# A change to a kernel

A Trainium2 kernel in Tile for eight cores. Each change is traced through the code before it is run; then its result is given, and at the end why.

## The inputs

From the reference program:

~~~python
D_MODEL = 2048
BATCH = 1
SEQ = 256
DEPTH = 1
N_META = 16
HEAD_DIM = 128
Q_BLOCK = 128
ROPE_THETA = 10000.0
EPS = 1e-6
NEG = -1e30
A_HEADS = 8
A_WIDTH = A_HEADS * HEAD_DIM
A_KV_RANK = 512
IDX_HEADS = 16
IDX_DIM = 64
TOPK_MAX = 256
B_HEADS = 8
B_WIDTH = B_HEADS * HEAD_DIM
N_GROUPS = 4
EXPERTS_PER_GROUP = 4
N_EXPERTS = N_GROUPS * EXPERTS_PER_GROUP
TOP_K_IN_GROUP = 2
D_FF_EXPERT = 512
IN_SPLITS = (A_WIDTH, A_KV_RANK, IDX_HEADS * IDX_DIM, IDX_DIM, IDX_HEADS,
             B_WIDTH, B_WIDTH, B_WIDTH, B_HEADS, D_MODEL, D_MODEL)
IN_WIDTH = (A_WIDTH + A_KV_RANK + IDX_HEADS * IDX_DIM + IDX_DIM + IDX_HEADS
            + 3 * B_WIDTH + B_HEADS + 2 * D_MODEL)
kernel_name = 'hybrid_dsa_fox_hier_moe'
_drawn_inputs = setup_float32
def setup_float32(seed: int = 0) -> dict:
    key = jax.random.key(0)
    ks = jax.random.split(key, 24)
    f32 = jnp.float32
    def nrm(k, shape, scale):
        return jax.random.normal(k, shape, f32) * scale
    def gain(k, shape):
        return 1.0 + 0.05 * jax.random.normal(k, shape, f32)
    return {
        'x': nrm(ks[0], (BATCH, SEQ, D_MODEL), 1.0),
        'meta_tokens': nrm(ks[1], (N_META, D_MODEL), 1.0),
        'g_mix': gain(ks[2], (DEPTH, D_MODEL)),
        'w_in': nrm(ks[3], (DEPTH, D_MODEL, IN_WIDTH), D_MODEL ** -0.5),
        'g_kv': gain(ks[4], (DEPTH, A_KV_RANK)),
        'w_kv_up': nrm(ks[5], (DEPTH, A_KV_RANK, 2 * A_WIDTH), A_KV_RANK ** -0.5),
        'g_idx_k': gain(ks[6], (DEPTH, IDX_DIM)),
        'b_f': 3.0 + nrm(ks[7], (DEPTH, B_HEADS), 0.5),
        'w_branch_a': nrm(ks[8], (DEPTH, A_WIDTH, D_MODEL), A_WIDTH ** -0.5),
        'w_branch_b': nrm(ks[9], (DEPTH, B_WIDTH, D_MODEL), B_WIDTH ** -0.5),
        'w_out': nrm(ks[10], (DEPTH, D_MODEL, D_MODEL), D_MODEL ** -0.5),
        'g_ffn': gain(ks[11], (DEPTH, D_MODEL)),
        'w_group': nrm(ks[12], (DEPTH, D_MODEL, N_GROUPS), D_MODEL ** -0.5),
        'b_group': nrm(ks[13], (DEPTH, N_GROUPS), 0.01),
        'w_expert': nrm(ks[14], (DEPTH, D_MODEL, N_EXPERTS), D_MODEL ** -0.5),
        'b_expert': nrm(ks[15], (DEPTH, N_EXPERTS), 0.01),
        'w_gate_e': nrm(ks[16], (DEPTH, N_EXPERTS, D_MODEL, D_FF_EXPERT), D_MODEL ** -0.5),
        'w_up_e': nrm(ks[17], (DEPTH, N_EXPERTS, D_MODEL, D_FF_EXPERT), D_MODEL ** -0.5),
        'w_down_e': nrm(ks[18], (DEPTH, N_EXPERTS, D_FF_EXPERT, D_MODEL), D_FF_EXPERT ** -0.5),
        'g_final': gain(ks[19], (D_MODEL,)),
    }
def setup_float32(seed=0):
    import zlib
    import numpy as np
    out = dict(_drawn_inputs(seed))
    spreads = {}
    factors = {'b_group': 3.516, 'b_expert': 17.9}
    for name, (base, spread) in spreads.items():
        noise = np.random.default_rng([zlib.crc32(name.encode()), seed]).standard_normal(out[name].shape)
        drawn = base * np.exp(spread * noise) if base else spread * noise
        out[name] = __import__('jax').numpy.asarray(drawn.astype(out[name].dtype))
    for name, factor in factors.items():
        out[name] = (out[name] * factor).astype(out[name].dtype)
    return out
def setup_inputs():
    return {k: jnp.asarray(v).astype(jnp.bfloat16) for k, v in setup_float32(0).items()}
~~~

## The kernel

This version passes the check below. Parts that the changes do not touch are left out, as marked.

~~~python
import numpy as np
import ml_dtypes
import concourse.bass as bass
from concourse import mybir
from concourse.kernels.custom_comms.operand import get_peer_info
from concourse.libnrt import PhysicalAddress
BF = mybir.dt.bfloat16
F32 = mybir.dt.float32
ALU = mybir.AluOpType
ACT = mybir.ActivationFunctionType
AX = mybir.AxisListType
GROUPS = [list(range(8))]
EPS = 1e-6
NEG = -1e30
SH = ("core_a", "core_b", "hbm")
T = 272
NB = 512
CAP = 64
def input_shard_spec():
    return {
        "b_f": (None, SH),
        "w_branch_a": (None, None, SH),
# ... lines 23 to 32 left out
def _positions():
    return np.concatenate([np.arange(16, 272), np.arange(16)])
def _rope(dim):
    half = dim // 2
    inv = 10000.0 ** (-np.arange(half, dtype=np.float64) / half)
    ang = inv[np.arange(128) % half][:, None] * _positions()[None, :]
    return np.cos(ang), np.sin(ang)
def _pack(packs):
    off, o = {}, 0
    for n, a in packs:
        off[n] = (o, a.shape[1])
        o += a.shape[1]
    return np.concatenate([a for _, a in packs], 1), off
def _tables():
# ... lines 47 to 52 left out
    cf, of = _pack([
        ("jm", jm), ("slot", np.where(p % 64 < CAP, p % 64 + 1.0, -1000.0)[:, None]),
        ("pidx", np.stack([p, p + 128.0], 1)),
    ])
# ... lines 57 to 59 left out
def kernel(tc, ins, outs):
    nc = tc.nc
    V, S, G, PE = nc.vector, nc.scalar, nc.gpsimd, nc.tensor
    out = outs[0]
    c1n, off1, c2n, off2, cfn, foff, qxn = _tables()
    c1_d, c2_d = nc.inline_tensor(c1n, name="c1"), nc.inline_tensor(c2n, name="c2")
    cf_d, qx_d = nc.inline_tensor(cfn, name="cf"), nc.inline_tensor(qxn, name="qx")
    TOK = [(128, 0), (128, 128), (16, 256)]
    from contextlib import ExitStack
    with ExitStack() as top:
        top.enter_context(tc.manual_schedule())
        main = top.enter_context(tc.sbuf_pool(name="main", bufs=1))
        psum = top.enter_context(tc.psum_pool(name="psum", bufs=8))
        def ps(shape, dt=F32):
            return psum.tile(shape, dt, name="ps", tag="ps")
        def sb(name, shape, dt=F32, **kw):
            return main.tile(shape, dt, name=name, **kw)
        ID = sb("ID", [128, 128], BF)
        C1 = sb("C1", [128, c1n.shape[1]], BF)
        C2 = sb("C2", [128, c2n.shape[1]], BF)
        CF = sb("CF", [128, cfn.shape[1]])
        UP = sb("UP", [128, 256], BF)
        IDF = sb("IDF", [128, 128])
        DUP = sb("DUP", [64, 128], BF)
        RDUP = sb("RDUP", [64, 128], BF)
        KIDX = sb("KIDX", [128, T], BF)
        IOTA = sb("IOTA", [128, 64])
        DIAG = sb("DIAG", [128, 128], BF)
# ... lines 88 to 90 left out
        def c(n, a=0, b=None):
            if n == "up":
                return UP[:, a:128 if b is None else b]
            if n in made:
                return made[n][:, :]
            t, offs = (C1, off1) if n in off1 else (C2, off2)
            o, w = offs[n]
            return t[:, o + a:o + (w if b is None else b)]
        def f(n):
            if n in made:
                return made[n][:, :]
            o, w = foff[n]
            return CF[:, o:o + w]
        EPSC = sb("EPSC", [128, 1])
        G.memset(EPSC[:], EPS)
        def rsqrt(dst, src, tmp, scale=1.0, bias=0.0):
            S.activation(tmp, src, ACT.Ln, scale=scale, bias=bias)
            S.activation(dst, tmp, ACT.Exp, scale=-0.5)
        WU0 = sb("WU0", [128, 16, NB], BF)
        XX = sb("XX", [128, 4096 + 16 * T], BF, tag="wu1")
        KV = sb("KV", [65, 2048 + 8 * 260 + 16 * T], BF, tag="wg1")
        WB = sb("WB", [128, 2, 8, 256], BF, tag="WB")
        WBA, WBB = WB[:, 0], WB[:, 1]
        WO = sb("WO", [128, 16, 256], BF)
        WR = sb("WR", [128, 2, 20], BF)
        WRf = sb("WRf", [128, 2, 20])
        XO = sb("XO", [128, 2, 256], BF)
        XOT = sb("XOT", [128, 2, 256], BF)
        ONE1 = sb("ONE1", [128, 1])
        V.memset(ONE1[:], 1.0)
        GFL = sb("GFL", [128, 512], BF)
        GF, GL = GFL[:, 0:256], GFL[:, 256:512]
        BB = sb("BB", [128, 23])
# ... lines 124 to 126 left out
        X = XX[:, 0:4096].rearrange("p (t d) -> p t d", t=2)
        xT = XX[:, 4096:].rearrange("p (k t) -> p k t", k=16)
        XM = sb("XM", [128, 2048], BF, tag="tybG")
        fb = sb("fb", [128, 2, 8], BF)
        fbG = sb("fbG", [128, 8, 2, 8], BF)
        KO = 2048 + 8 * 260
        wkvu = KV[0:64, 0:2048].rearrange("p (s c) -> p s c", s=8)
        wkvs = KV[:, 2048:KO].rearrange("p (s c) -> p s c", s=8)
        ckv_all = KV[:, KO:KO + 8 * T].rearrange("p (s c) -> p s c", s=8)
        mk = KV[0:32, KO + 8 * T:].rearrange("p (s c) -> p s c", s=8)
        E65 = sb("E65", [65, 128], BF)
        G16 = sb("G16", [25, 128], BF)
        gT = sb("gT", [128, 25])
        qx = sb("qx", [128, 1])
        win = ins["w_in"][0]
        DEPTH = 4
        SYNC = mybir.DependencyInfo(mybir.DependencyClass.Sync, mybir.DependencyReason.DATA)
        queue, hold = [], []
        def small(o, i):
            nc.sync.dma_start(out=o, in_=i)
        def ld(o, i, eng=None, throttle=True):
            d = (eng or nc.sync).dma_start(out=o, in_=i)
            if throttle and len(queue) >= DEPTH:
                tc.add_manual_dep(d.ins, queue[-DEPTH].ins.name, SYNC, reason="pace loads")
            if hold:
                tc.add_manual_dep(d.ins, hold.pop().ins.name, SYNC, reason="leave the queues to an exchange")
            queue.append(d)
        def wload(tile_ap, cols, step, *between):
            src = cols.rearrange("(k p) c -> p k c", p=128)
            n = src.shape[1]
            between = list(between)
            for k in range(0, n, step):
                ld(tile_ap[:, k:k + step, :], src[:, k:k + step, :])
                if between:
                    small(*between.pop(0))
        V.memset(G16[:], 0.0)
        V.memset(XM[:], 0.0)
        G.iota(DIAG[:], [[1, 128]], base=0, channel_multiplier=-1, allow_small_or_imprecise_dtypes=True)
        warm = sb("warm", [128, 512], BF, tag="nb")
        G.memset(warm[:], 0.0)
        V.tensor_scalar(ID[:], DIAG[:], 0.0, None, op0=ALU.is_equal)
        G.memset(UP[:, 128:256], 1.0)
        G.iota(KIDX[:], [[1, T]], base=0, channel_multiplier=0, allow_small_or_imprecise_dtypes=True)
        G.memset(KIDX[:, 256:272], -1.0)
        G.iota(IOTA[:], [[1, 64]], base=1, channel_multiplier=0, allow_small_or_imprecise_dtypes=True)
        if CAP < 64:
            G.memset(IOTA[:, CAP:64], -1000.0)
        G.memset(E65[:], 0.0)
        G.memset(E65[64:65, :], 1.0)
        G.memset(wkvs[64:65], 0.0)
        G.memset(wkvs[:, :, 256:260], 0.0)
        G.memset(wkvs[64:65, :, 256:257], 1.0)
        ld(G16[0:16, :], ins["g_mix"][0].rearrange("(k p) -> k p", p=128), nc.scalar, False)
        ld(G16[16:24, 0:64], ins["g_kv"][0].rearrange("(k p) -> k p", p=64), nc.scalar, False)
        ld(G16[24:25, 0:64], ins["g_idx_k"][:, :], nc.scalar, False)
        ld(XM[0:16, :], ins["meta_tokens"][:, :], nc.scalar, False)
        S.preload_act_table_set("natural_log_exp_and_others")
        for hf in range(2):
            cs = slice(hf * 1024, hf * 1024 + 1024)
            for t in range(2):
                ld(X[:, t, cs], ins["x"][0, t * 128:(t + 1) * 128, cs], None, False)
        wkw = sb("wkw", [128, 16, 80], BF, tag="wkw")
        wload(wkw[:], win[:, 2560:2640], 8)
        XMr = sb("XMr", [128, 256], BF, tag="t1", bufs=2)
        small(XMr[:], ins["meta_tokens"].rearrange("t (e c) -> (t e) c", e=8))
        pid = nc.sync.partition_id()
        wqi = sb("wqi", [128, 16, 128], BF, tag="wvf")
        WP = sb("WP", [128, 2, 16, 256], BF, tag="wd1")
        odd = pid % 2
        C1s, C2s = sb("C1s", [32, c1n.shape[1]], BF, tag="yR"), sb("C2s", [64, c2n.shape[1]], BF, tag="tybG")
        ROW = sb("ROW", [1, 536], BF, tag="nb")
        wckv = sb("wckv", [128, 16, 72], BF, tag="wckv")
        kvs = ins["w_kv_up"][0].rearrange("(s p) c -> p s c", p=64)
        wload(wqi[:], win[:, bass.ds(pid * 128 + 1536, 128)], 4, (C1s[:], c1_d[:, :]))
        wload(WP[:, 0], win[:, bass.ds(pid * 128 + odd * (4688 - 128), 256)], 4,
              (fb[:], win[bass.ds(pid * 256, 256), 5712:5720].rearrange("(k p) c -> p k c", p=128)), (CF[:], cf_d[:, :]),
              (qx[:], qx_d[bass.ds(pid, 1), :, :].rearrange("a p m -> p (a m)")))
        wload(wckv[:, :, 0:64], win[:, bass.ds(pid * 64 + 1024, 64)], 8, (C2s[:], c2_d[:, :]), (ROW[:, 532:533], ins["b_f"][0].partition_broadcast(1)))
        ld(wkvu[:, :, 0:128], kvs[:, :, bass.ds(pid * 128, 128)])
        ld(wkvu[:, :, 128:256], kvs[:, :, bass.ds(pid * 128 + 1024, 128)])
        wload(WP[:, 1], win[:, bass.ds(pid * 128 + (odd * (1024 - 128) + 2640), 256)], 4,
              (ROW[:, 0:256], ins["g_ffn"][0].partition_broadcast(1)), (ROW[:, 256:512], ins["g_final"][:].partition_broadcast(1)),
              (ROW[:, 512:516], ins["b_group"][0].partition_broadcast(1)), (ROW[:, 516:532], ins["b_expert"][0].partition_broadcast(1)))
        junk = sb("junk", [128, 2, 2048], BF, tag="wd0")
        ss, sq, ssm = sb("ss", [128, 3]), sb("sq", [128, 2, 3]), sb("ssm", [128, 1])
        V.memset(sq[:], 0.0)
        fl = sb("fl", [128, 3])
        V.memset(fl[:], 0.0)
        for i in range(8):
            p = ps([128, 512])
            PE.matmul(p[:], warm[:, 0:128], warm[:], start=True, stop=True)
        pidv = V.partition_id()
        pidg = G.partition_id()
        H = [slice(0, 1024), slice(1024, 2048)]
        def squares(eng, src, a, j):
            o = junk[0:src.shape[0], 0 if eng is S else 1, H[a]]
            if eng is S:
                S.activation(o, src, ACT.Square, accum_out=sq[0:src.shape[0], a, j:j + 1])
            else:
                V.scalar_tensor_tensor(o, src, 1.0, src, op0=ALU.mult, op1=ALU.mult, accum_out=sq[0:src.shape[0], a, j:j + 1])
        squares(S, X[:, 0, H[0]], 0, 0)
        V.tensor_scalar(UP[:, 0:128], DIAG[:], 0.0, None, op0=ALU.is_ge)
        for R, w in ((R64, 32), (R128, 64)):
            to, fr = [r[:].rearrange("p (b h w) -> p b h w", h=2, w=w) for r in (R, ID)]
            V.tensor_scalar(to[:, :, 0], fr[:, :, 1], -1.0, None, op0=ALU.mult)
            V.tensor_copy(to[:, :, 1], fr[:, :, 0])
        V.tensor_reduce(S32[:], ID[:].rearrange("p (a m) -> p m a", a=4), axis=AX.X, op=ALU.add)
        V.tensor_copy(SEL32[:].rearrange("p (a m) -> p a m", a=4), S32[:].unsqueeze(1).to_broadcast([128, 4, 32]))
        V.tensor_copy(IDF[:], ID[:])
        SEL16 = sb("SEL16", [128, 16])
        V.tensor_reduce(SEL16[:], ID[:].rearrange("p (t e) -> p t e", e=8), axis=AX.X, op=ALU.add)
        G.tensor_copy(XO[:, 0, :], X[:, 0, bass.ds(pidg * 256, 256)])
        G.tensor_copy(XO[:, 1, :], X[:, 1, bass.ds(pidg * 256, 256)])
        p = ps([128, 25], BF)
        PE.transpose(p[:], G16[:], ID[0:25, 0:25])
        V.tensor_copy(gT[:], p[:])
        G.tensor_copy(DUP[:].rearrange("p (a m) -> p a m", a=2), ID[0:64, 0:64].unsqueeze(1).to_broadcast([64, 2, 64]))
        G.tensor_copy(RDUP[:].rearrange("p (a m) -> p a m", a=2), c("r64")[0:64, 0:64].unsqueeze(1).to_broadcast([64, 2, 64]))
        for k in range(16):
            t = ps([128, T], BF)
            for i in range(2):
                PE.transpose(t[:, i * 128:(i + 1) * 128], X[:, i, k * 128:(k + 1) * 128], ID[:])
            PE.matmul(t[:, 256:272], XM[:, k * 128:(k + 1) * 128], ID[:, 0:16], is_transpose=True)
            if k % 2 == 0:
                V.tensor_scalar(xT[:, k, :], t[:], gT[:, k:k + 1], None, op0=ALU.mult)
            else:
                S.activation(xT[:, k, :], t[:], ACT.Copy, scale=gT[:, k:k + 1])
        squares(V, X[:, 1, H[0]], 0, 1)
        squares(S, X[:, 0, H[1]], 1, 0)
        squares(V, X[:, 1, H[1]], 1, 1)
        V.scalar_tensor_tensor(junk[:, 1, 0:256], XMr[:], 1.0, XMr[:], op0=ALU.mult, op1=ALU.mult, accum_out=ssm[:])
        V.tensor_tensor(ss[:], sq[:, 0, :], sq[:, 1, :], op=ALU.add)
        def project(w, n):
            p = ps([128, n])
            for k in range(16):
                PE.matmul(p[:], w[:, k, :], xT[:, k, 0:n], start=(k == 0), stop=(k == 15))
            return p
        def rope(dst, raw, rot, cos, sin, n, nm):
            p = ps([128, n])
            PE.matmul(p[:], rot, raw[:], start=True, stop=True)
            t1 = sb("t1" + nm, [128, n], BF, tag="t1", bufs=2)
            t2 = sb("t2" + nm, [128, n], BF, tag="t2", bufs=2)
            V.tensor_tensor(t1[:], raw[:], cos, op=ALU.mult)
            V.tensor_tensor(t2[:], p[:], sin, op=ALU.mult)
            V.tensor_tensor(dst[:], t1[:], t2[:], op=ALU.add)
        pk = ps([80, T])
        for k in range(16):
            PE.matmul(pk[:], wkw[:, k, :], xT[:, k, :], start=(k == 0), stop=(k == 15))
        ksq = sb("ksq", [64, T], BF)
        S.activation(ksq[:], pk[0:64, :], ACT.Square, scale=0.125)
        wiT = sb("wiT", [80, 256])
        S.activation(wiT[64:80, :], pk[64:80, 0:256], ACT.Copy)
        pq = ps([128, 256])
        def queries(ks):
            for k in ks:
                PE.matmul(pq[:], wqi[:, k, :], xT[:, k, 0:256], start=(k == 0), stop=(k == 15))
        queries(range(8))
        pr = [[ps([128, T])]]
        def pair(b, h, ks):
            for k in ks:
                PE.matmul(pr[b][h][:], WP[:, b, k, h * 128:(h + 1) * 128], xT[:, k, :], start=(k == 0), stop=(k == 15))
        def replicate(dst, sel, src):
            for a in range(2):
                pp = ps([128, T])
                PE.matmul(pp[:], sel, src[:, a * T:(a + 1) * T], start=True, stop=True)
                S.activation(dst[:, a * T:(a + 1) * T], pp[:], ACT.Copy)
        replicate(C1, SEL32[0:32, :], C1s)
        p = ps([128, T])
        for i, (n, o) in enumerate(TOK[0:2]):
            PE.matmul(p[:, o:o + n], ss[0:n, i:i + 1].to_broadcast([n, 128]), IDF[0:n, 0:n], start=True, stop=True)
        PE.matmul(p[:, 256:272], ssm[:].to_broadcast([128, 128]), SEL16[:], start=True, stop=True)
        p16 = ps([16, 1])
        PE.matmul(p16[:], SEL16[:], ssm[:], start=True, stop=True)
        pm = ps([64, T])
        PE.matmul(pm[:], c("one")[0:64, 0:64], ksq[:], start=True, stop=True)
        epsb = sb("epsb", [64, T])
        V.tensor_scalar(epsb[:], p[0:64, :], EPS / 2048, EPS * EPS, op0=ALU.mult, op1=ALU.add)
        krs = sb("krs", [64, T], tag="krs")
        V.tensor_tensor(krs[:], pm[:], epsb[:], op=ALU.add)
        V.tensor_copy(ss[0:16, 2:3], p16[:])
        rsqrt(krs[:], krs[:], krs[:])
        wio = sb("wio", [80, 4, 32])
        V.tensor_copy(wio[64:80], wiT[64:80, bass.ds(pidv * 32, 32)].unsqueeze(1).to_broadcast([16, 4, 32]))
        queries(range(8, 16))
        pw = ps([128, 16])
        PE.matmul(pw[:], wio[64:80].rearrange("p j q -> p (j q)"), IDF[64:80, 64:80], start=True, stop=True)
        own = sb("own", [128, 16])
        V.tensor_copy(own[:], pw[:])
        prod = sb("prod", [128, 2, 2, 4])
        wsel = sb("wsel", [128, 4])
        for gh in range(2):
            V.tensor_tensor(prod[:, gh], own[:].rearrange("p (gl j gh) -> p gh gl j", gl=2, j=4, gh=2)[:, gh],
                            f("jm").unsqueeze(1).to_broadcast([128, 2, 4]), op=ALU.mult)
        V.tensor_reduce(wsel[:], prod[:].rearrange("p a b j -> p (a b) j"), axis=AX.X, op=ALU.add)
        qi = sb("qi", [128, 256], BF)
        S.activation(qi[:], pq[:], ACT.Copy)
        pair(0, 0, range(4))
        kin = sb("kin", [64, T], BF)
        V.scalar_tensor_tensor(kin[:], pk[0:64, :], gT[0:64, 24:25], krs[:], op0=ALU.mult, op1=ALU.mult)
        q_send = sb("q_send", [128, 256], BF)
        rope(q_send, qi, c("r64"), c("ci", 0, 256), c("si", 0, 256), 256, "qi")
        p1, p2 = ps([128, T]), ps([128, T])
        PE.matmul(p1[:], DUP[:], kin[:], start=True, stop=True)
        PE.matmul(p2[:], RDUP[:], kin[:], start=True, stop=True)
        kc_i, ks_i, kiR = sb("kc_i", [128, T], BF), sb("ks_i", [128, T], BF), sb("kiR", [128, T], BF)
        V.tensor_tensor(kc_i[:], p1[:], c("ci"), op=ALU.mult)
        V.tensor_tensor(ks_i[:], p2[:], c("si"), op=ALU.mult)
        V.tensor_tensor(kiR[:], kc_i[:], ks_i[:], op=ALU.add)
        pair(0, 0, range(4, 16))
        msb = sb("msb", [128, T], tag="msb")
        rsb = sb("rsb", [128, T])
        rsqrt(rsb[:], p[:], msb[:], 1 / 2048, EPSC[:, 0:1])
        def compress():
            for k in range(16):
                PE.matmul(pck[:], wckv[:, k, :], xT[:, k, :], start=(k == 0), stop=(k == 15))
        cm = sb("cm", [128, 2, T], BF)
        q_all = sb("q_all", [128, 8, 32], BF)
        RZ = sb("RZ", [128, 2, 2, 2, T], BF, tag="tyaG")
        with tc.collective(replica_groups=GROUPS, shared_outs=[q_all[:], ckv_all, RZ[:, 1], fbG[:], mk], sems=6) as cc:
            i0 = cc.remote_dma_broadcast_einops(q_all[:], q_send[:].rearrange("p (s q) -> p s q", s=8), remote_sem=cc.sems[0],
                                                rearrange="R p S q -> S p R q")
            i2 = cc.remote_dma_broadcast_einops(fbG[:], fb[:], remote_sem=cc.sems[4], repeat="R p k h -> S p R k h")
            cc.wait_inc(cc.sems[4], i2, acquire=[fbG[:]])
            G.tensor_copy(wckv[:, :, 64:72], fbG[:].rearrange("p r k h -> p (r k) h"))
            for t in range(2):
                G.tensor_scalar(cm[:, t, :], c("kidx"), f("pidx")[:, t:t + 1], NEG, op0=ALU.is_gt, op1=ALU.mult)
            rs3 = sb("rs3", [128, 3])
            rsqrt(rs3[:], ss[:], rs3[:], 1 / 2048, EPSC[:, 0:1])
            fsel = sb("fsel", [72, 1])
            rsq = sb("rsq", [128, 2])
            mine = sb("mine", [128, T], BF)
            cc.wait_inc(cc.sems[0], i0, acquire=[q_all[:]])
            selw = sb("selw", [128, 4, 128], BF)
            for g in range(4):
                V.tensor_scalar(selw[:, g, :], c("sel"), wsel[:, g:g + 1], None, op0=ALU.mult)
            V.tensor_scalar(mine[:], c("kidx"), qx[:, 0:1], NEG, op0=ALU.is_gt, op1=ALU.mult)
            S.activation(RZ[:, 0, 0, 0, :], pr[0][0][:], ACT.Copy)
# ... lines 364 to 373 left out
            for g in range(4):
                r = sb("relu", [128, T], BF, bufs=4)
                if g % 2:
                    V.tensor_scalar(r[:], pg4[g][:], 0.0, None, op0=ALU.max)
# ... lines 378 to 384 left out
            score = sb("score", [128, T])
            V.tensor_tensor(score[:], p_s[:], mine[:], op=ALU.add)
            V.tensor_scalar(rsq[:], rs3[:, 0:2], 128 ** -0.5, None, op0=ALU.mult)
            V.tensor_copy(fsel[64:72], IDF[64:72, bass.ds(pidv + 64, 1)])
# ... lines 389 to 392 left out
            def largest(i, cur):
                V.max(m8[:, i, :], cur[:])
                if i < 8:
                    V.match_replace(work[i % 2][:], m8[:, i, :], cur[:], -3e38)
                return work[i % 2]
# ... lines 398 to 402 left out
            S.activation(RZ[:, 0, 0, 1, :], pr[0][1][:], ACT.Copy)
            replicate(C2, DUP[:], C2s)
            pck = ps([72, T])
            compress()
# ... lines 407 to 429 left out
            pf_ = ps([128, 3])
            for i, (n, o) in enumerate(TOK):
                PE.matmul(pf_[0:n, i:i + 1], fT[64:72, o:o + n], fsel[64:72], start=True, stop=True)
            for i, (n, o) in enumerate(TOK):
                S.activation(fl[0:n, i:i + 1], pf_[0:n, i:i + 1], ACT.Identity, scale=rs3[0:n, i:i + 1], bias=bfcf[0:n])
            for i in range(4, 9):
# ... lines 436 to 478 left out
        va = sb("va", [128, 3, 128], BF)
        for i, (n, o) in enumerate(TOK):
            p = ps([128, 129])
            for r in range(8):
# ... lines 483 to 485 left out
        def ropes(dst, raw, w, nm):
            p = ps([128, w])
            PE.matmul(p[:], c("r128"), raw, start=True, stop=True)
            t1, t2 = sb("t1" + nm, [128, w], BF, tag="t1", bufs=2), sb("t2" + nm, [128, w], BF, tag="t2", bufs=2)
            V.tensor_tensor(t1[:], raw, c("ck", 0, w), op=ALU.mult)
            V.tensor_tensor(t2[:], p[:], c("sk", 0, w), op=ALU.mult)
            V.tensor_tensor(dst[:], t1[:], t2[:], op=ALU.add)
        V.tensor_tensor(ka[:], pka[:], crs[:], op=ALU.mult)
        ropes(kaR, ka[:], T, "ka")
        ropes(qaR, qa, 256, "qa")
        vb = sb("vb", [128, 3, 128], BF)
        pv = ps([128, 3, 128], BF)
        for i, (n, o) in enumerate(TOK):
            PE.transpose(pv[0:n, i, :], vT[:, o:o + n], ID[:])
        for i, (n, o) in enumerate(TOK):
            S.activation(vb[0:n, i, :], pv[0:n, i, :], ACT.Copy, scale=rs3[0:n, i:i + 1])
        S.preload_act_table_set("exp_and_others")
# ... lines 503 to 505 left out
        for o, w, terms in parts:
            terms = [(a, i, n, m) for i, n, m in terms for a in range(2)]
            for x, (a, i, n, m) in enumerate(terms):
                PE.matmul(pc[:, o:o + w], lh[0:n, a, i:i + 1].to_broadcast([n, 128]), c(m)[0:n, 0:w], start=(x == 0), stop=(x == len(terms) - 1))
        nb = sb("nb", [128, 2, T], tag="nb")
        for t in range(2):
            V.tensor_tensor(nb[:, t, :], cm[:, t, :], pc[:], op=ALU.subtract)
        GAB = sb("GAB", [128, 2, 16, 256], BF, tag="wd0")
        wload(GAB[:, 0], win[:, bass.ds(pid * 256 + 5720, 256)], 4)
        wload(GAB[:, 1], win[:, bass.ds(pid * 256 + 7768, 256)], 4)
        wload(WBA, ins["w_branch_a"][0], 4)
        small(WR[:, :, 0:4], ins["w_group"][0].rearrange("(k p) c -> p k c", p=128))
        wload(WBB, ins["w_branch_b"][0], 4)
        small(WR[:, :, 4:20], ins["w_expert"][0].rearrange("(k p) c -> p k c", p=128))
        wload(WO[:], ins["w_out"][0], 4)
        WG0 = sb("WG0", [128, 16, NB], BF, tag="wg0")
        wload(WG0[:], ins["w_gate_e"][0, 0], 2)
        wload(WU0[:], ins["w_up_e"][0, 0], 2)
        def gate_part(b, t, p, ks):
            for k in ks:
                PE.matmul(p[:], GAB[:, b, k, t * 128:(t + 1) * 128], xT[:, k, 0:256], start=(k == 0), stop=(k == 15))
            return b, t, p
        def gate(b, t):
            return gate_part(b, t, ps([128, 256]), range(16))
# ... lines 530 to 532 left out
        TILES = [[0, 2], [0, 1, 2]]
        sms, pes = {}, {}
        def exps(srcs, scales, nm):
            mx, sm = sb("mx" + nm, [128, 2]), sb("sm" + nm, [128, 2])
            pe = [sb("pe" + nm, [128, T], BF, bufs=2) for t in range(2)]
            for t in range(2):
                V.tensor_reduce(mx[:, t:t + 1], srcs[t], axis=AX.X, op=ALU.max, negate=True)
                if scales is not None:
                    V.tensor_tensor(mx[:, t:t + 1], mx[:, t:t + 1], scales[:, t:t + 1], op=ALU.mult)
                S.activation(pe[t][:], srcs[t], ACT.Exp, bias=mx[:, t:t + 1], scale=1.0 if scales is None else scales[:, t:t + 1],
                             accum_out=sm[:, t:t + 1])
            return pe, sm
        def norm(pe, sm, t):
            V.reciprocal(sm[:, t:t + 1], sm[:, t:t + 1])
            V.tensor_scalar(pe[t][:], pe[t][:], sm[:, t:t + 1], None, op0=ALU.mult)
        def flip(pe, nm, t):
            pT = sb("pT" + nm, [128, 3, 128], BF, bufs=2)
            pt = ps([128, 3, 128], BF)
            for i in TILES[t]:
                n, o = TOK[i]
                PE.transpose(pt[0:n, i, :], pe[t][:, o:o + n], ID[:])
            V.tensor_copy(pT[:, 0:t + 1, :], pt[:, 0:t + 1, :])
            V.tensor_copy(pT[0:16, 2, :], pt[0:16, 2, :])
            return pT
        def values(dst, v, pT, t):
            py = ps([128, 128])
            for a, i in enumerate(TILES[t]):
                n = TOK[i][0]
                PE.matmul(py[:], v[0:n, i, :], pT[0:n, i, :], start=(a == 0), stop=(i == TILES[t][-1]))
            S.activation(dst[:, t * 128:(t + 1) * 128], py[:], ACT.Copy)
        def gate_out(b, t, p):
            gp = sb("gp", [128, 256], bufs=2)
            V.tensor_tensor(gp[:], p[:], rsb[:, 0:256], op=ALU.mult)
            S.activation(gates[b][:, t, :], gp[:], ACT.Tanh, scale=0.5)
        ya_send, yb_send = sb("ya_send", [128, 256], BF), sb("yb_send", [128, 256], BF)
        lg = [sb("lg", [128, T], bufs=2) for t in range(2)]
        pB = [ps([128, T]) for t in range(2)]
        for t in range(2):
            PE.matmul(pB[t][:], qb[:, t * 128:(t + 1) * 128], kb[:], start=True, stop=True)
            V.scalar_tensor_tensor(lg[t][:], pB[t][:], rsq[:, t:t + 1], nb[:, t, :], op0=ALU.mult, op1=ALU.add)
        pA = [ps([128, T]) for t in range(2)]
        for t in range(2):
            PE.matmul(pA[t][:], qaR[:, t * 128:(t + 1) * 128], kaR[:], start=True, stop=False)
            for j in range(4):
                PE.matmul(pA[t][32 * j:32 * j + 32, :], ID[0:32, 0:32], mk[:, 4 * t + j, :], start=False, stop=True, tile_position=(0, 32 * j))
        peA, smA = exps([a[:] for a in pA], rsq, "A")
        g01 = gate(0, 1)
# ... lines 580 to 598 left out
        gate_out(*g01)
        ybG = sb("ybG", [128, 8, 256], BF, tag="tybG")
        yaG = sb("yaG", [128, 8, 256], BF, tag="tyaG")
        mG = sb("mG", [128, 8, 2, 256], BF, tag="wd1")
        with tc.collective(replica_groups=GROUPS, shared_outs=[yaG[:], ybG[:], mG[:]], sems=4) as cc:
# ... lines 604 to 611 left out
            for t in range(2):
                p = ps([128, 256])
                for h in range(8):
                    PE.matmul(p[:], WBA[:, h, t * 128:(t + 1) * 128], yaG[:, h, :], start=(h == 0), stop=(h == 7))
                V.scalar_tensor_tensor(mA[:, t, :], gates[0][:, t, :], 1.0, p[:], op0=ALU.add, op1=ALU.mult)
            for t in range(2):
                p = ps([128, 256])
                for h in range(8):
                    PE.matmul(p[:], WBB[:, h, t * 128:(t + 1) * 128], ybG[:, h, :], start=(h == 0), stop=(h == 7))
                V.scalar_tensor_tensor(mB[:, t, :], gates[1][:, t, :], 1.0, p[:], op0=ALU.add, op1=ALU.mult)
                ms = V.tensor_tensor(m_send[:, t, :], mA[:, t, :], mB[:, t, :], op=ALU.add)
            WG1 = sb("WG1", [128, 16, NB], BF, tag="wg1")
            WU1 = sb("WU1", [128, 16, NB], BF, tag="wu1")
            WG, WU = [WG0, WG1], [WU0, WU1]
            wds = [ins["w_down_e"][0, e].rearrange("(k p) c -> p k c", p=128) for e in range(2)]
            w1 = [(dst, ins[n][0, 1].rearrange("(k p) c -> p k c", p=128), k) for dst, n in ((WG1, "w_gate_e"), (WU1, "w_up_e"))
                  for k in range(0, 16, 2)]
            def w1load(a, b):
                for dst, src, k in w1[a:b]:
                    ld(dst[:, k:k + 2, :], src[:, k:k + 2, :])
# ... lines 632 to 641 left out
        for d in range(2):
            p = ps([128, 256], BF)
            for t in range(2):
                PE.transpose(p[:, t * 128:(t + 1) * 128], XO[:, t, d * 128:(d + 1) * 128], ID[:])
            S.activation(XOT[:, d, :], p[:], ACT.Copy)
        for d in range(2):
            V.tensor_scalar(WRf[:, d, :], WR[:, d, :], GFf[:, d:d + 1], None, op0=ALU.mult)
        S.preload_act_table_set("natural_log_exp_and_others")
        hT = main.tile([128, 2, 256], F32, name="hT")
        u_send = main.tile([128, 2, 256], BF, name="u_send")
        rl_send = main.tile([128, 2, 21], F32, name="rl_send")
        RT = 2048.0 ** -0.5
        hsq = main.tile([128, 2, 256], BF, name="hsq", tag="wckv")
        uG = main.tile([128, 8, 2, 256], BF, name="uG", tag="WB")
        rlG = main.tile([128, 9, 42], F32, name="rlG")
# ... lines 657 to 663 left out
        for a in range(2):
            for d in range(2):
                for r in range(8):
                    PE.matmul(po[d][:], WO[:, 2 * r + a, d * 128:(d + 1) * 128], mG[:, r, a, :], start=(a == 0 and r == 0), stop=(a == 1 and r == 7))
        for d in range(2):
            V.scalar_tensor_tensor(hT[:, d, :], po[d][:], 0.5, XOT[:, d, :], op0=ALU.mult, op1=ALU.add)
            S.activation(hsq[:, d, :], hT[:, d, :], ACT.Square, scale=RT)
        prl, psq = [ps([128, 20]) for t in range(2)], ps([128, 2])
# ... lines 672 to 683 left out
        htok = main.tile([128, 2, 256], F32, name="htok", tag="mB")
        hh = [main.tile([128, 2, 256], BF, name=f"hh{a}", tag=f"gate{a}") for a in range(2)]
# ... lines 686 to 695 left out
        def wdload(dst, src):
            for a in range(2):
                for ft in range(4):
                    cs = slice(a * 1024, a * 1024 + 1024)
                    ld(dst[:, ft, cs], src[:, ft, cs])
        WD0 = sb("WD0", [128, 4, 2048], BF, tag="wd1")
        wdload(WD0, wds[0])
        WD1 = main.tile([128, 4, 2048], BF, name="WD1", tag="wd0")
        WD = [WD0, WD1]
# ... lines 705 to 708 left out
        with tc.collective(replica_groups=GROUPS, shared_outs=[uG[:], rlG[:]], sems=2) as cc:
# ... lines 710 to 713 left out
            rl = main.tile([128, 2, 21], F32, name="rl")
            V.tensor_reduce(rl[:].rearrange("p t c -> p (t c)"), rlG[:].rearrange("p r c -> p c r"), axis=AX.X, op=ALU.add)
            rs2 = main.tile([128, 2], F32, name="rs2")
            rsqrt(rs2[:], rl[:, :, 20], rs2[:])
            cc.wait_inc(cc.sems[0], i0, acquire=[uG[:]])
        lgt = main.tile([128, 2, 20], F32, name="lgt")
        for t in range(2):
            V.scalar_tensor_tensor(lgt[:, t, :], rl[:, t, 0:20], rs2[:, t:t + 1], RB, op0=ALU.mult, op1=ALU.add)
        gm = main.tile([128, 2], F32, name="gm")
        V.tensor_reduce(gm[:], lgt[:, :, 0:4], axis=AX.X, op=ALU.max)
        gd = main.tile([128, 2, 4], F32, name="gd")
        V.tensor_tensor(gd[:], lgt[:, :, 0:4], gm[:].unsqueeze(2).to_broadcast([128, 2, 4]), op=ALU.subtract)
        gneg = main.tile([128, 2, 4], F32, name="gneg")
        V.tensor_scalar(gneg[:], gd[:], 0.0, NEG, op0=ALU.is_lt, op1=ALU.mult)
        em = main.tile([128, 2, 16], F32, name="em")
        e8 = main.tile([128, 2, 8], F32, name="e8")
        mskb = main.tile([128, 2, 16], BF, name="mskb")
        ew = main.tile([128, 2, 16], F32, name="ew")
        den = main.tile([128, 2], F32, name="den")
        V.tensor_tensor(em[:].rearrange("p t (g e) -> p (t g) e", g=4), lgt[:, :, 4:20].rearrange("p t (g e) -> p t g e", g=4),
                        gneg[:].rearrange("p t g -> p (t g)").unsqueeze(2).to_broadcast([128, 8, 4]), op=ALU.add)
        for t in range(2):
            V.max(e8[:, t, :], em[:, t, :])
        V.tensor_tensor(mskb[:], em[:], e8[:, :, 1:2].to_broadcast([128, 2, 16]), op=ALU.is_ge)
        vv = main.tile([128, 2, 16], F32, name="vv")
        for t in range(2):
# ... lines 740 to 750 left out
        vo = main.tile([128, 2, 2], F32, name="vo")
        V.tensor_copy(vo[:], vv[:, :, bass.ds(pidv * 2, 2)])
        D = main.tile([128, 2, 2, 64], BF, name="D")
# ... lines 754 to 756 left out
        def halves(eng):
            eng.tensor_copy(hh[0][:], htok[:])
            eng.tensor_tensor(hh[1][:], htok[:], hh[0][:], op=ALU.subtract)
        xg = main.tile([128, 16, 128], BF, name="xg", tag="tyaG")
# ... lines 761 to 771 left out
        fullest = main.tile([128, 1], mybir.dt.int32, name="fullest")
        V.tensor_reduce(fullest[:], pn[:], axis=AX.X, op=ALU.max)
        ge = main.tile([128, 2, 4], F32, name="ge")
        S.activation(ge[:], gd[:], ACT.Exp)
        gs = main.tile([128, 2], F32, name="gs")
        V.tensor_reduce(gs[:], ge[:], axis=AX.X, op=ALU.add)
        V.tensor_tensor(ew[:], em[:], e8[:, :, 0:1].to_broadcast([128, 2, 16]), op=ALU.subtract)
        S.activation(ew[:], ew[:], ACT.Exp)
        S.preload_act_table_set("exp_and_others")
        V.tensor_tensor(ew[:], ew[:], mskb[:], op=ALU.mult)
        V.tensor_reduce(den[:], ew[:], axis=AX.X, op=ALU.add)
        V.tensor_tensor(den[:], den[:], gs[:], op=ALU.mult)
        V.tensor_tensor(den[:], den[:], rs2[:], op=ALU.mult)
        V.reciprocal(den[:], den[:])
        vg = main.tile([128, 2, 16], BF, name="vg")
        V.tensor_copy(vg[:], vv[:])
        go = main.tile([128, 2, 2], BF, name="go")
        for t in range(2):
            V.tensor_scalar(go[:, t, :], ew[:, t, bass.ds(pidv * 2, 2)], den[:, t:t + 1], 0.5, op0=ALU.mult, op1=ALU.mult)
        SE = main.tile([128, 1024], BF, name="SE", tag="WO")
        G.tensor_copy(SE[:].rearrange("p (e s) -> p e s", s=64), ID[:, 0:16].unsqueeze(2).to_broadcast([128, 16, 64]))
        GR = main.tile([128, 8, 256], BF, name="GR", tag="tybG")
        vgT = main.tile([128, 256], BF, name="vgT")
        G.memset(vgT[:], 0.0)
        halves(G)
        act = [main.tile([128, 4, 64], BF, name=f"act{e}") for e in range(2)]
        gsl = main.tile([128, 2], F32, name="gsl")
        def flip_counts():
            p = ps([16, 256], BF)
            for t in range(2):
                PE.transpose(p[:, t * 128:(t + 1) * 128], vg[:, t, :], ID[:])
            V.tensor_copy(vgT[0:16, :], p[:])
        def slot_gates(d, n):
            p = ps([n, 2])
            for e in range(2):
                for t in range(2):
                    PE.matmul(p[:, e:e + 1] if n == 64 else p[:], d[:, t, e, :] if n == 64 else d[:, t].rearrange("p e s -> p (e s)"),
                              go[:, t, e:e + 1] if n == 64 else go[:, t, :], start=(t == 0), stop=(t == 1))
                if n == 128:
                    break
            return p
        def spread(r):
            p = ps([128, 256])
            PE.matmul(p[:], SE[:, bass.ds(r * 128, 128)], vgT[:], start=True, stop=True)
            return p
        def combiner(r):
            p = spread(r)
            V.tensor_scalar(GR[:, r, :], p[:], f("slot"), None, op0=ALU.is_equal)
        ys = main.tile([128, 8, 256], BF, name="ys", tag="wvf")
        def evac(e, n, src, eng):
            dst = ys[64 * e:64 * e + 64, 2 * n:2 * n + 2, :].rearrange("p s c -> p (s c)")
            gate = gsl[64 * (n % 2):64 * (n % 2) + 64, e:e + 1]
            if eng is S:
                S.activation(dst, src, ACT.Copy, scale=gate)
            else:
                V.tensor_scalar(dst, src, gate, None, op0=ALU.mult)
        def down(e, py):
            for a in range(2):
                for ft in range(4):
                    for b in range(2):
                        n = 2 * a + b
                        PE.matmul(py[n], act[e][:, ft, :], WD[e][:, ft, n * 512:(n + 1) * 512],
                                  start=(ft == 0), stop=(ft == 3), tile_position=(0, 64 * b))
        for e in range(2):
# ... lines 836 to 851 left out
            th = main.tile([128, 4, 64], F32, name="th", tag="lg", bufs=2)
            S.activation(th[:], pg[:], ACT.Tanh, scale=0.5)
            if e == 1:
                S.preload_act_table_set("natural_log_exp_and_others")
            V.scalar_tensor_tensor(th[:], th[:], 1.0, pg[:], op0=ALU.add, op1=ALU.mult)
            V.tensor_tensor(act[e][:], th[:], pu2[:], op=ALU.mult)
        py = [ps([128, 512]) for _ in range(6)]
# ... lines 859 to 866 left out
        sl2 = main.tile([128, 1], F32, name="sl2")
        def further():
            V.tensor_scalar(vo[:], vo[:], -float(CAP), None, op0=ALU.add)
            V.tensor_scalar(sl2[:], sl2[:], float(CAP), None, op0=ALU.add)
            D2 = main.tile([128, 2, 2, 64], BF, name="D2", tag="D2")
            for t in range(2):
                for e in range(2):
                    V.tensor_scalar(D2[:, t, e, :], f("iota"), vo[:, t, e:e + 1], rs2[:, t:t + 1], op0=ALU.is_equal, op1=ALU.mult)
            gs2 = main.tile([64, 2], F32, name="gs2")
            V.tensor_copy(gs2[:], slot_gates(D2, 64)[:])
            xg2 = main.tile([128, 16, 128], BF, name="xg2", tag="tyaG")
# ... lines 878 to 887 left out
            with tc.For_i(0, 16) as k:
                for w, ws in enumerate((WG, WU)):
                    for e in range(2):
                        PE.matmul(pgu[w][e][:], xg2[:, bass.ds(k, 1), e * 64:(e + 1) * 64].rearrange("p a c -> p (a c)"),
                                  ws[e][:, bass.ds(k, 1), :].rearrange("p a c -> p (a c)"), start=False, stop=True, skip_group_check=True)
            a2 = main.tile([64, 2, 512], BF, name="a2", tag="wkw")
            a2T = main.tile([128, 4, 128], BF, name="a2T")
            p = ps([128, 4, 128], BF)
            for e in range(2):
                th2 = main.tile([64, 512], F32, name="th2", tag="nb")
                S.activation(th2[:], pgu[0][e][:], ACT.Tanh, scale=0.5)
                V.scalar_tensor_tensor(th2[:], th2[:], 1.0, pgu[0][e][:], op0=ALU.add, op1=ALU.mult)
                V.tensor_tensor(a2[:, e], th2[:], pgu[1][e][:], op=ALU.mult)
                for ft in range(4):
                    PE.transpose(p[:, ft, 64 * e:64 * e + 64], a2[:, e, ft * 128:(ft + 1) * 128], ID[0:64, 0:64])
            V.tensor_copy(a2T[:], p[:])
            ys2 = main.tile([128, 8, 256], BF, name="ys2", tag="tyaG")
# ... lines 905 to 911 left out
            yR2 = main.tile([128, 8, 256], BF, name="yR2")
# ... lines 913 to 918 left out
            with tc.For_i(0, 8) as r:
                p1 = spread(r)
                gr2 = main.tile([128, 256], BF, name="gr2", tag="gr2")
# ... lines 922 to 925 left out
            for t in range(2):
                V.tensor_tensor(htok[:, t, :], htok[:, t, :], ph[t][:], op=ALU.add)
        most = nc.values_load(fullest[0:1, 0:1], min_val=0, max_val=256)
        with tc.If(most > CAP):
            V.tensor_copy(sl2[:], f("slot"))
# ... lines 931 to 935 left out
        for t in range(2):
            for d in range(2):
                for a in range(2):
                    PE.matmul(pf[t][d][:], ID[:], hh[a][:, t, d * 128:(d + 1) * 128], start=(a == 0), stop=False)
        yR = main.tile([128, 8, 256], BF, name="yR", tag="yR")
        HALF = [slice(0, 64), slice(64, 128)]
        with tc.collective(replica_groups=GROUPS, shared_outs=[yR[:]], sems=2) as cc:
            for e, hs in enumerate(HALF):
                i0 = cc.remote_dma_broadcast_einops(yR[hs], ys[hs], remote_sem=cc.sems[e], rearrange="R p S c -> S p R c")
            for e, hs in enumerate(HALF):
                cc.wait_inc(cc.sems[e], i0, acquire=[yR[hs]])
        o_send = main.tile([128, 2, 256], BF, name="o_send")
        OO = main.tile([128, 2, 8, 256], BF, name="OO", tag="wg0")
        s_send = main.tile([128, 2, 2], F32, name="s_send")
        sG = main.tile([128, 2, 17], F32, name="sG")
        G.memset(sG[:, :, 16:17], EPS)
        of = main.tile([128, 2, 8, 256], BF, name="of", tag="wg1")
        sf = main.tile([128, 2], F32, name="sf")
        sj = main.tile([128, 17], F32, name="sj")
        for t in range(2):
            for d in range(2):
                for r in range(8):
                    PE.matmul(pf[t][d][:], GR[:, r, t * 128:(t + 1) * 128], yR[:, r, d * 128:(d + 1) * 128], start=False, stop=(r == 7))
            for d in range(2):
                cs = slice(d * 128, d * 128 + 128)
                S.activation(hsq[:, 0, 0:128], pf[t][d][:], ACT.Square, scale=RT, accum_out=s_send[:, t, d:d + 1])
                V.tensor_tensor(o_send[:, t, cs], pf[t][d][:], GL[:, cs], op=ALU.mult)
        with tc.collective(replica_groups=GROUPS, shared_outs=[OO[:], sG[:]], sems=6) as cc:
            for t in range(2):
                i1 = cc.remote_dma_broadcast_einops(sG[:, t, 0:16], s_send[:, t, :], remote_sem=cc.sems[4 + t], repeat="R p q -> S p (R q)")
                for j, hs in enumerate(HALF):
                    i0 = cc.remote_dma_broadcast_einops(OO[hs, t], o_send[hs, t, :], remote_sem=cc.sems[2 * t + j], repeat="R p q -> S p R q")
            def scale(t):
                cc.wait_inc(cc.sems[4 + t], i1, acquire=[sG[:, t]])
                S.activation(sj[:], sG[:, t], ACT.Copy, accum_out=sf[:, t:t + 1])
                rsqrt(sf[:, t:t + 1], sf[:, t:t + 1], sf[:, t:t + 1])
            scale(0)
            for t in range(2):
                for j, hs in enumerate(HALF):
                    cc.wait_inc(cc.sems[2 * t + j], i0, acquire=[OO[hs, t]])
                    n = 1
# ... lines 977 to 986 left out
~~~

## The check

Each version is built for the chip and then run in the instruction-level simulator with its race detector on. The run must end, and the outputs must be finite and agree with the reference within bounds. A version can fail by a data race, a semaphore race, a deadlock, NaN or inf, wrong values, a read of memory that it has not written, or a refusal by the build. The simulator fills memory that was never written with NaN and refuses most reads of bytes that still belong to an earlier tile. Tile gives a tile its slot at its first write; tiles of one tag take their slots in the order in which the code first writes them, while other ready work may be reordered; a deadlock over slots is found when the kernel is built.

## Change 1, to the kernel above

~~~diff
--- before.py
+++ after.py
@@ -187,13 +187,11 @@
                 ld(X[:, t, cs], ins["x"][0, t * 128:(t + 1) * 128, cs], None, False)
         wkw = sb("wkw", [128, 16, 80], BF, tag="wkw")
         wload(wkw[:], win[:, 2560:2640], 8)
-        XMr = sb("XMr", [128, 256], BF, tag="t1", bufs=2)
-        small(XMr[:], ins["meta_tokens"].rearrange("t (e c) -> (t e) c", e=8))
         pid = nc.sync.partition_id()
         wqi = sb("wqi", [128, 16, 128], BF, tag="wvf")
         WP = sb("WP", [128, 2, 16, 256], BF, tag="wd1")
         odd = pid % 2
-        C1s, C2s = sb("C1s", [32, c1n.shape[1]], BF, tag="yR"), sb("C2s", [64, c2n.shape[1]], BF, tag="tybG")
+        C1s, C2s = sb("C1s", [32, c1n.shape[1]], BF, tag="yR"), WO[0:64].rearrange("p k c -> p (k c)")[:, 0:c2n.shape[1]]
         ROW = sb("ROW", [1, 536], BF, tag="nb")
         wckv = sb("wckv", [128, 16, 72], BF, tag="wckv")
         kvs = ins["w_kv_up"][0].rearrange("(s p) c -> p s c", p=64)
@@ -208,7 +206,7 @@
               (ROW[:, 0:256], ins["g_ffn"][0].partition_broadcast(1)), (ROW[:, 256:512], ins["g_final"][:].partition_broadcast(1)),
               (ROW[:, 512:516], ins["b_group"][0].partition_broadcast(1)), (ROW[:, 516:532], ins["b_expert"][0].partition_broadcast(1)))
         junk = sb("junk", [128, 2, 2048], BF, tag="wd0")
-        ss, sq, ssm = sb("ss", [128, 3]), sb("sq", [128, 2, 3]), sb("ssm", [128, 1])
+        ss, sq = sb("ss", [128, 3]), sb("sq", [128, 2, 3])
         V.memset(sq[:], 0.0)
         fl = sb("fl", [128, 3])
         V.memset(fl[:], 0.0)
@@ -233,8 +231,6 @@
         V.tensor_reduce(S32[:], ID[:].rearrange("p (a m) -> p m a", a=4), axis=AX.X, op=ALU.add)
         V.tensor_copy(SEL32[:].rearrange("p (a m) -> p a m", a=4), S32[:].unsqueeze(1).to_broadcast([128, 4, 32]))
         V.tensor_copy(IDF[:], ID[:])
-        SEL16 = sb("SEL16", [128, 16])
-        V.tensor_reduce(SEL16[:], ID[:].rearrange("p (t e) -> p t e", e=8), axis=AX.X, op=ALU.add)
         G.tensor_copy(XO[:, 0, :], X[:, 0, bass.ds(pidg * 256, 256)])
         G.tensor_copy(XO[:, 1, :], X[:, 1, bass.ds(pidg * 256, 256)])
         p = ps([128, 25], BF)
@@ -254,8 +250,7 @@
         squares(V, X[:, 1, H[0]], 0, 1)
         squares(S, X[:, 0, H[1]], 1, 0)
         squares(V, X[:, 1, H[1]], 1, 1)
-        V.scalar_tensor_tensor(junk[:, 1, 0:256], XMr[:], 1.0, XMr[:], op0=ALU.mult, op1=ALU.mult, accum_out=ssm[:])
-        V.tensor_tensor(ss[:], sq[:, 0, :], sq[:, 1, :], op=ALU.add)
+        squares(V, XM[0:16, H[0]], 0, 2)
         def project(w, n):
             p = ps([128, n])
             for k in range(16):
@@ -276,6 +271,8 @@
         S.activation(ksq[:], pk[0:64, :], ACT.Square, scale=0.125)
         wiT = sb("wiT", [80, 256])
         S.activation(wiT[64:80, :], pk[64:80, 0:256], ACT.Copy)
+        squares(S, XM[0:16, H[1]], 1, 2)
+        V.tensor_tensor(ss[:], sq[:, 0, :], sq[:, 1, :], op=ALU.add)
         pq = ps([128, 256])
         def queries(ks):
             for k in ks:
@@ -292,18 +289,14 @@
                 S.activation(dst[:, a * T:(a + 1) * T], pp[:], ACT.Copy)
         replicate(C1, SEL32[0:32, :], C1s)
         p = ps([128, T])
-        for i, (n, o) in enumerate(TOK[0:2]):
+        for i, (n, o) in enumerate(TOK):
             PE.matmul(p[:, o:o + n], ss[0:n, i:i + 1].to_broadcast([n, 128]), IDF[0:n, 0:n], start=True, stop=True)
-        PE.matmul(p[:, 256:272], ssm[:].to_broadcast([128, 128]), SEL16[:], start=True, stop=True)
-        p16 = ps([16, 1])
-        PE.matmul(p16[:], SEL16[:], ssm[:], start=True, stop=True)
         pm = ps([64, T])
         PE.matmul(pm[:], c("one")[0:64, 0:64], ksq[:], start=True, stop=True)
         epsb = sb("epsb", [64, T])
         V.tensor_scalar(epsb[:], p[0:64, :], EPS / 2048, EPS * EPS, op0=ALU.mult, op1=ALU.add)
         krs = sb("krs", [64, T], tag="krs")
         V.tensor_tensor(krs[:], pm[:], epsb[:], op=ALU.add)
-        V.tensor_copy(ss[0:16, 2:3], p16[:])
         rsqrt(krs[:], krs[:], krs[:])
         wio = sb("wio", [80, 4, 32])
         V.tensor_copy(wio[64:80], wiT[64:80, bass.ds(pidv * 32, 32)].unsqueeze(1).to_broadcast([16, 4, 32]))
~~~

### Trace

**Step 1. Hunks in order.**
- Hunk 1a removes tile `XMr` (tag `t1`, bufs=2) and its `small` DMA on the sync queue.
- Hunk 1b makes `C2s` a view of partitions 0 to 63 of `WO`, columns 0 to `c2n.shape[1]`, instead of a tile of tag `tybG`.
- Hunk 2 drops `ssm`.
- Hunk 3 drops `SEL16` and its `V.tensor_reduce`.
- Hunk 4 replaces the `XMr` square and the early `ss` add by `squares(V, XM[0:16, H[0]], 0, 2)`.
- Hunk 5 adds `squares(S, XM[0:16, H[1]], 1, 2)` after `wiT` and puts the `ss` add there.
- Hunk 6 extends the loop to all of `TOK`, and drops the `SEL16` matmuls, PSUM tile `p16` and the copy into `ss[0:16, 2:3]`.

**Step 2. Removed tile `XMr` and tag `t1`.** The remaining tiles of the tag are `t1qi` and the later rope temporaries, all with bufs=2. The widest is [128, 272] bf16, 544 bytes, while `XMr` took 512, so the slot size stays. The removed DMA was issued through `small`, which does not append to `queue`, so the index `queue[-DEPTH]` picks the same loads as before. Printed uses of `XMr`, `ssm` and `SEL16` were the square, the two matmuls and the reduce; all are removed. No printed line still names them.

**Step 3. Is the view `C2s` well formed?** `WO` is [128, 16, 256] bf16, so `WO[0:64]` flattens to [64, 4096] with unit step. The slice takes `c2n.shape[1]` columns. `_tables` is partly left out, so that width is not printed. `replicate(C2, DUP[:], C2s)` fills `C2` in two pieces of 272, 544 columns in all, and `c("ck")` and `c("sk")` are 272 wide each. A width of 544 lies inside 4096. The load is `(C2s[:], c2_d[:, :])`, the same shape as the old [64, n] tile. The matmul operand `src[:, a * T:(a + 1) * T]` is [64, 272] from partition 0, and `DUP` is [64, 128] from partition 0, so both agree on K=64.

**Step 4. Does the view collide with other bytes of `WO`?** The first write to `WO` is now the small DMA between the `wckv` loads. The last reads of the view are the two PE matmuls of `replicate(C2, ...)`, inside the first collective. `wload(WO[:], ins["w_out"][0], 4)` comes later in the code. Its first chunk, `WO[:, 0:4, :]`, covers flat columns 0 to 1023 and overlaps the 544. Both go through the same tile, so Tile tracks the write-after-read and the chunk waits for the PE.

The four chunks at k=0, 4, 8, 12 then rewrite all 4096 columns on 128 partitions. The final `PE.matmul(po[d][:], WO[:, 2 * r + a, ...])` therefore reads only w_out. The other tile of the tag, `SE`, is first written after `po`. No printed line reads `WO` between the two loads.

**Step 5. Could that wait form a cycle on the sync queue?** The first w_out chunk waits for PE work in the first collective. That work needs `C2s`, `DUP`, `xT`, `wckv` and the earlier projections, all loaded by DMAs issued before GAB and w_out. No load behind w_out is needed for `replicate(C2, ...)`, so the queue cannot hold itself up. In the other direction, the `C2s` load used to wait for the slot of `XM`; that wait is gone, so the loads behind it depend on less.

**Step 6. Tag `tybG`.** Its tiles were `XM`, `C2s`, `ybG`, `GR`; now `XM`, `ybG`, `GR`. `XM` is read last by the square on S, just after `wiT`. `ybG` is written in the second collective, long after. Dropping a middle tile removes a release and leaves the order. The size stays 4096 bytes, set by `XM` and `ybG`.

**Step 7. The new squares, run by hand.** For V: `src.shape[0]` is 16, `o = junk[0:16, 1, 0:1024]`, and the accumulator goes to `sq[0:16, 0, 2:3]`. For S: `o = junk[0:16, 0, 1024:2048]` and `sq[0:16, 1, 2:3]`. Both columns lie inside [128, 2, 3].

Rows 0 to 15 of `XM` come from the meta DMA after `V.memset(XM[:], 0.0)`, so they are written and hold the raw values; gain is applied only on the way into `xT`. On V the inputs are the same SBUF operand, so both start in the same quadrant and the hang the Trainium skill describes for inputs in different quadrants does not apply.

`junk` is still live: GAB, the next tile of `wd0`, is written later. The two engines use different halves of `junk` and different columns of `sq`.

**Step 8. Is `ss` complete before its readers?** `V.memset(sq[:], 0.0)` covers all rows. The add now follows all six squares: tokens 0 and 1 in both halves, and meta in both halves. It crosses from S to V, and Tile orders it through `sq`. `ss[16:128, 2]` is 0+0, so `rsqrt(rs3[:], ss[:], ...)` takes the logarithm of EPS there, which is finite. `ss[0:16, 2]` is the sum over 2048 columns, the value the copy from `p16` used to deliver.

**Step 9. The third trip of the matmul loop.** i=2 gives n=16, o=256: lhsT is `ss[0:16, 2:3]` broadcast to [16, 128], rhs `IDF[0:16, 0:16]`, output `p[:, 256:272]`. Element [m, j] is ss[j, 2] for each m, matching `_positions` order with meta last. `IDF` was copied from `ID` earlier. The three matmuls each use start=True in one bank on disjoint columns. The Trainium skill says such a start clears bits and not data, and no matmul accumulates here, so trips 0 and 1 keep their values. All 272 columns are written before `epsb` and `rsb` read them.

**Step 10. PSUM slots and engine order.** `p16` is gone, so one fewer bank is live around `pm`. The chain is PE `pk`, S `ksq`, `wiT`, the square, V `ss`, then the PE matmuls into `p`. `pk` needs only `wkw` and `xT`. V before the `ss` add has nothing waiting on a later PE instruction, and S has only `wiT` and earlier work ahead of the square. The `replicate(C1, ...)` tiles are freed by S after that square. No edge points backwards.

**Step 11. Weighing.** No fault appears in any hunk. The riskiest new access is the early use of `WO` as a landing area. It is closed by the place of `replicate(C2, DUP[:], C2s)` ahead of `wload(WO[:], ...)` in the same tile, and by that load's full overwrite. What remains open is the unseen width in `_tables` and any hidden use of a removed name. The forecast is that the version passes.

Verdict before the run: it passes the check (chance of passing: 90 in 100).

### Result

The version passed the check.

## Why change 1 passed

A near version deadlocked:

~~~text
concourse.bass_interp.DeadlockException: Deadlock detected!
Tile RZ_443 (needed by I-445, InstRemoteDMABroadcastHostgenTriggerAnt from kernel.py::338) is waiting for a slot of tag 'tyaG' of pool 'main' (bufs=1); all of that tag's slots are held by C2s_174.
Tile WG1_1530 (needed by I-1532, InstDMACopy from kernel.py::148) is waiting for a slot of tag 'wg1' of pool 'main' (bufs=1); all of that tag's slots are held by KV_121.
If the tiles on a line above must be live at the same time, raise bufs= for their tag or give some of them another tag.
[cut]
~~~

From that version to this one:

~~~diff
--- before.py
+++ after.py
@@ -192,5 +192,5 @@
         WP = sb("WP", [128, 2, 16, 256], BF, tag="wd1")
         odd = pid % 2
-        C1s, C2s = sb("C1s", [32, c1n.shape[1]], BF, tag="yR"), sb("C2s", [64, c2n.shape[1]], BF, tag="tyaG")
+        C1s, C2s = sb("C1s", [32, c1n.shape[1]], BF, tag="yR"), WO[0:64].rearrange("p k c -> p (k c)")[:, 0:c2n.shape[1]]
         ROW = sb("ROW", [1, 536], BF, tag="nb")
         wckv = sb("wckv", [128, 16, 72], BF, tag="wckv")
~~~

The easiest place to break is the home of `C2s`. Its last readers are the two matmuls of `replicate(C2, DUP[:], C2s)`, inside the first collective, so its bytes stay taken until then.

The near version differs in one line: there `C2s` was a tile of tag `tyaG`. `RZ` has that tag, and the message says it waits for a slot held by `C2s_174`, needed by I-445, a remote broadcast trigger from kernel.py::338. Counted on from the last hunk of change 1, line 338 is the `with tc.collective(...)` line of the first collective, so entering the collective already needs `RZ`. By the code, the collective names `RZ[:, 1]` in `shared_outs`, and `S.activation(RZ[:, 0, 0, 0, :], ...)` precedes `replicate(C2, ...)`. So `RZ` needs the only slot before the last readers of `C2s` have run. The second line, `WG1` waiting for `KV`, is likely a consequence.

The rule comes from the message: with bufs=1, the next tile of a tag waits for the slot until the earlier tile is finished with, so the earlier tile's last readers must not themselves come behind that wait. Here `WO[0:64]...` keeps `C2s` out of `tyaG`. The next writer of those bytes, `wload(WO[:], ins["w_out"][0], 4)`, comes after `replicate(C2, ...)` and overwrites all of `WO`.

Leaving `tybG` also keeps the `C2s` load from waiting for `XM`, which the added `squares(S, XM[0:16, H[1]], 1, 2)` now holds until after `wiT`. No run of that older tag with the new squares is shown.

The trace in hindsight. Steps 4 and 5 decided it: the w_out load follows the reads of the view, and nothing those reads need is loaded behind it. One clause of step 5 is false: it calls `DUP` and `xT` loaded by DMAs, but `G.tensor_copy` makes `DUP` from `ID`, and `xT` is computed from `X`, `XM` and `gT`. Its conclusion stands, since the loads behind `X`, `XM` and `gT` also precede w_out. Step 6 saw that a middle tile leaves `tybG`, but the trace never tried `tyaG`, the tag that deadlocked. Step 3 inferred 544 columns while `_tables` is partly left out. The pass settles for the simulator that the width fits and that no removed name is missed; it shows nothing about the chip.

To carry over. When a staging buffer is moved to another tag or into another tile's bytes, compare its last read with the first need of the next tile or write there, counting buffers that a collective names in `shared_outs`.
